# A change to a kernel

A Trainium2 kernel in raw Bass. Each change is traced through the code before it is run; then its result is given, and at the end why.

## The inputs

From the reference program:

~~~python
D_MODEL = 1024
BATCH = 1
SEQ = 256
DEPTH = 2
N_MIXERS = 2
N_META = 16
GRID_W = 64
NA_KH = 8
NA_KW = 16
NA_HEADS = 16
NA_HEAD_DIM = D_MODEL // NA_HEADS
DA_HEADS = 8
DA_HEAD_DIM = D_MODEL // (2 * DA_HEADS)
T5_BUCKETS = 32
T5_MAX_DIST = 128
Q_BLOCK = 128
D_FF = int(math.ceil(8 * D_MODEL / 3 / 128)) * 128
FFN_RES = 0.5
RMS_EPS = 1e-6
N_A_LAYERS = (DEPTH + 1) // 2
N_B_LAYERS = DEPTH // 2
DEPTH_2 = 1
MIX_WIDTH = D_MODEL
ATT_HEADS = 8
ATT_HEAD_DIM = 64
ATT_W = ATT_HEADS * ATT_HEAD_DIM
ROPE_DIM = ATT_HEAD_DIM // 4
ROPE_THETA = 500000.0
MOBA_BLOCK = 256
MOBA_TOPK = 3
Q_BLOCK_2 = 64
MLSTM_HEADS = 4
MLSTM_QK_DIM = 64
MLSTM_V_DIM = 128
ML_QK_W = MLSTM_HEADS * MLSTM_QK_DIM
ML_V_W = MLSTM_HEADS * MLSTM_V_DIM
MLSTM_CHUNK = 64
D_FF_2 = 4 * D_MODEL
EPS = 1e-6
IN_SPLITS = (ATT_W, ATT_W, ATT_W, ML_QK_W, ML_QK_W, ML_V_W, ML_V_W, MLSTM_HEADS, MLSTM_HEADS)
IN_WIDTH = 3 * ATT_W + 2 * ML_QK_W + 2 * ML_V_W + 2 * MLSTM_HEADS
_drawn_inputs = setup_inputs
def setup_inputs(seed=0):
    out = dict(first_inputs(seed))
    for name, value in second_inputs(seed + 1).items():
        if name != "x":
            out[name + "_2"] = value
    return out
def setup_inputs(seed=0):
    import zlib
    import numpy as np
    out = dict(_drawn_inputs(seed))
    spreads = {}
    factors = {'da_subln_g': 3.53,
     'g_mix_pre_2': 3.539,
     'b_igate_2': 64.0,
     'g_mlstm_out_2': 74.02,
     'g_mix_post_2': 16.738,
     'g_mlp_pre_2': 54.027,
     'g_mlp_post_2': 80.216}
    for name, (base, spread) in spreads.items():
        noise = np.random.default_rng([zlib.crc32(name.encode()), seed]).standard_normal(out[name].shape)
        drawn = base * np.exp(spread * noise) if base else spread * noise
        out[name] = __import__('jax').numpy.asarray(drawn.astype(out[name].dtype))
    for name, factor in factors.items():
        out[name] = (out[name] * factor).astype(out[name].dtype)
    return out
~~~

## The kernel

This version passes the check below. Parts that the changes do not touch are left out, as marked.

~~~python
import math
from contextlib import ExitStack
import numpy as np
import concourse.bass as bass
from concourse import mybir
ALU = mybir.AluOpType
ACT = mybir.ActivationFunctionType
AX_X = mybir.AxisListType.X
F32 = mybir.dt.float32
F32R = mybir.dt.float32r
I32 = mybir.dt.int32
P = 128
D = 1024
DC = D // P
NX = 256
NM = 16
NT = NX + NM
FF = 2816
FC = FF // P
# ... lines 20 to 49 left out
NA, DA, MIX, MLP = 1, 4, 6, 7
SHARED_OUT = (DA,)
# ... lines 52 to 63 left out
        self.p0, self.a0, self.panels, self.groups = panel, group, panels, groups
# ... lines 65 to 78 left out
PHASES = phases()
# ... lines 80 to 88 left out
    ph = PHASES[phase_index]
# ... lines 90 to 93 left out
def program(nc, A, out):
    with ExitStack() as ctx:
# ... lines 96 to 118 left out
        sq_sum = sb("sq_sum", [P, 2, NT])
# ... lines 120 to 249 left out
        panel_used = sem("panel_used")
        acc_free = sem("acc_free")
# ... lines 252 to 257 left out
        sq_added = sem("sq_added")
# ... lines 259 to 263 left out
        hidf_ready = sem("hidf_ready")
        hid_hi_ready = sem("hid_hi_ready")
        hid_ready = sem("hid_ready")
# ... lines 267 to 348 left out
        def source(phase_index, i, j):
            k, second = divmod(phase_index, 2)
            k0, nk = parts_of(phase_index)[j]
            if k in (NA, DA, MIX):
                first = {NA: A["na_w_qkv"][0], DA: A["da_w_qkv"][0], MIX: A["w_in_2"][0]}[k]
                last = {NA: A["na_w_o"][0], DA: A["da_w_o"][0], MIX: A["w_out_2"][0]}[k]
# ... lines 355 to 396 left out
        def additions(event):
            return 3 * event
# ... lines 399 to 412 left out
        def _(sp):
# ... lines 414 to 468 left out
            for n, ph in enumerate(PHASES):
                bodies = ph.panels // 4
# ... lines 471 to 512 left out
        def _(pe):
# ... lines 514 to 522 left out
            def panel(n, i, j, free, o, chunks, first, last, rhs_hi, rhs_lo, wait_rhs, halfway=None, at=4, inside=None):
                p = i * 4 + (PHASES[n].p0 + j)
                pe.wait_ge(w_lo_ready, p + 1)
                if free is not None:
                    wait(pe, acc_free, free)
# ... lines 528 to 536 left out
            def last_panel(k_, free, chunks, only, rhs_hi, rhs_lo):
# ... lines 538 to 541 left out
                if free is not None:
                    pe.wait_ge(acc_free, free)
# ... lines 544 to 557 left out
            def shared_chunk(n, base, tokens, k):
                    ph = PHASES[n]
                    pe.wait_ge(x_hi_ready, base + k + 1)
                    for j in range(2):
                        if k == 0:
                            pe.wait_ge(w_lo_ready, ph.p0 + j + 1)
                            pe.wait_ge(acc_free, ph.a0 - 1 + (1 if n == 2 * NA + 2 else j))
# ... lines 565 to 599 left out
            def fourth_panel(k_, tokens):
                ph = PHASES[2 * k_]
                slot = (ph.p0 + 3) % SLOTS
                pe.wait_ge(w_lo_ready, ph.p0 + 4)
                for m, bank in enumerate((aux[:, 3, :], acc[:, 1, 1, :])):
                    if m == 1:
                        pe.wait_ge(acc_free, ph.a0 + 2)
# ... lines 607 to 611 left out
            def ready_heads(k_):
                def ready(k):
                    pe.wait_ge(x_ready, SPLIT_HEADS[k_] + k + 1)
                return ready
            def from_x(k_, tokens, before_panel=None, inside=None, inside_third=None):
                n = 2 * k_
                ph = PHASES[n]
                def one(i, j, free, halfway=None, wait_rhs=lambda k: None, at=4, inside=None):
                    panel(n, i, j, free, banks(n, i, j), range(8), True, True, x_hi[:, :, 0:tokens], x_lo[:, :, 0:tokens],
                          wait_rhs, halfway, at, inside)
                def free(i, j):
                    return i * 4 + (ph.a0 + j - 1)
                sums = lambda: sum_all(k_, tokens)
                if k_ == 0:
                    opening_panel()
                    for j in range(1, 4):
                        one(0, j, None if j == 2 else free(0, j), sums if j == 1 else None, at=6)
                    table_lines()
                else:
                    first_panels(k_, tokens)
                    one(0, 2, ph.a0, sums, at=1)
                    fourth_panel(k_, tokens)
                bodies = ph.panels // 4
                if before_panel is not None:
                    for i in range(1, bodies):
                        for j in range(4):
                            if i == bodies - 1:
# ... lines 639 to 645 stand in the diff
                    one(bodies, j, free(bodies, j))
            def na_turn(c):
                s = mixers[NA]
                if c == 0:
                    pe.wait_ge(s["evicted"], 2)
                    pe.wait_ge(meta_copied, 2)
                if c == 2:
# ... lines 653 to 662 left out
            def from_na_heads():
                n = 2 * NA + 1
                ph = PHASES[n]
                slot = ph.p0 % SLOTS
                pe.wait_ge(w_lo_ready, ph.p0 + 1)
# ... lines 668 to 675 left out
                for j in (1, 2):
                    panel(n, 0, j, ph.a0 + j - 1, out_bank(NA, j), range(8), True, True, x_hi[:, :, 0:NT], x_lo[:, :, 0:NT],
                          lambda k: None)
                last_panel(NA, ph.a0 + 2, range(8), True, x_hi[:, :, 0:NT], x_lo[:, :, 0:NT])
            def from_turning_heads(k_, tokens):
                n = 2 * k_ + 1
                ph = PHASES[n]
                keep_warm(aux[:, 1, :], 10)
                for c in range(8 + 2):
                    if c < 8:
                        turn_head(k_, c, False)
                    if c >= 2:
                        shared_chunk(n, SPLIT_HEADS[k_], tokens, c - 2)
                panel(n, 0, 2, None, banks(n, 0, 2), range(8), True, True, x_hi[:, :, 0:tokens], x_lo[:, :, 0:tokens],
                      lambda k: None)
                last_panel(k_, ph.a0 + 2, range(8), True, x_hi[:, :, 0:tokens], x_lo[:, :, 0:tokens])
            def down(k_, units_before, rhs_hi, rhs_lo, parts, chunks_per_unit):
                n = 2 * k_ + 1
                ph = PHASES[n]
                def ready(k):
                    if k % chunks_per_unit == 0:
                        pe.wait_ge(hid_ready, units_before + k // chunks_per_unit + 1)
                for g in range(4):
                    for j, (k0, nk) in enumerate(parts):
                        if (g, j) == (3, 3):
                            last_panel(k_, None, range(k0, k0 + nk), False, rhs_hi, rhs_lo)
                        else:
                            panel(n, g, j, ph.a0 + g - 1 if j == 0 else None, acc[:, g % 2, :, :], range(k0, k0 + nk), j == 0,
                                  j == 3, rhs_hi, rhs_lo, ready if g == 0 else lambda k: None)
            def row_products(slot, kk, k, t, b, first, last):
# ... lines 706 to 716 left out
            def down_rows(units_before):
                ph = PHASES[2 * MLP + 1]
                for p in range(ph.panels):
                    slot = (ph.p0 + p) % SLOTS
                    last = p == ph.panels - 1
                    pe.wait_ge(w_lo_ready, ph.p0 + p + 1)
                    pe.wait_ge(hid_ready, units_before + p + 1)
                    if last:
                        pe.wait_ge(acc_free, ph.a0)
                        pe.wait_ge(h_scaled, 4 * MLP)
# ... lines 727 to 739 left out
            def sum_all(k_, tokens):
                pe.wait_ge(sq_added, additions(2 * k_) + 3)
                wait(pe, sd_ready, 2 * k_)
                wait(pe, floor_ready, k_)
# ... lines 744 to 747 left out
            def sum_most(k_, tokens):
                pe.wait_ge(sq_added, additions(2 * k_ + 1) + 3)
                pe.wait_ge(sd_ready, 2 * k_ + 1)
                pe.wait_ge(sq_ready, squares_before(2 * k_ + 1) + 4)
                nc.tensor.matmul(ps_post[:, 0:tokens], ones[:, :], sq_sum[:, 0, 0:tokens], start=True, stop=False)
                nc.tensor.matmul(ps_post[:, 0:tokens], ones[:, :], sq[:, 1, 0, 0:tokens], start=False, stop=False)
            def sum_rest(k_, tokens):
                if k_ in SHARED_OUT:
                    pe.wait_ge(acc_free, PHASES[2 * k_ + 1].a0 + 3)
                keep_warm(aux[:, 0, :], 2)
                pe.wait_ge(sq_ready, squares_before(2 * k_ + 1) + 5)
# ... lines 759 to 765 left out
            def turn_values(k, b):
# ... lines 767 to 773 left out
                for c in (2 * b, 2 * b + 1):
# ... lines 775 to 779 left out
                    else:
                        pe.wait_ge(acc_free, ph.a0 + place + 1)
# ... lines 782 to 793 left out
            def mix_queries_turn(q):
                if q == 4:
                    pe.wait_ge(mixers[MIX]["v_copied"], 2)
                    pe.wait_ge(acc_free, PHASES[2 * MIX].a0 + 9)
                    rotate_chunk(0, aux[:, 0, 0:NX])
                    rotate_chunk(1, aux[:, 1, 0:NX])
            def mix_keys_turn(q):
                if q == 4:
                    pe.wait_ge(rope_done, 2)
                    pe.wait_ge(acc_free, PHASES[2 * MIX].a0 + 11)
# ... lines 804 to 813 left out
            def mix_attention():
# ... lines 815 to 818 left out
                for step in range(n + 3):
# ... lines 820 to 827 left out
                    if step in (0, 3, 6, 9):
                        hd = step // 3
                        if hd == 0:
                            pe.wait_ge(acc_free, PHASES[2 * MIX].a0 + 11)
# ... lines 832 to 863 left out
                    if step >= 3:
                        u = step - 3
                        if u == 0:
                            pe.wait_ge(acc_free, PHASES[2 * MIX].a0 + 12)
# ... lines 868 to 896 left out
            def from_mix_heads():
# ... lines 898 to 900 left out
                pe.wait_ge(w_lo_ready, ph.p0 + 1)
# ... lines 902 to 935 left out
            def da_early_scores(q):
                s = mixers[DA]
                if q == 2:
                    pe.wait_ge(s["vm_copied"], 1)
                    pe.wait_ge(acc_free, PHASES[2 * DA].a0 + 9)
# ... lines 941 to 1008 left out
            def da_attention():
                s = mixers[DA]
                for step in range(16 + 3):
                    if step == 3:
                        pe.wait_ge(acc_free, PHASES[2 * DA].a0 + 12)
# ... lines 1014 to 1130 left out
        def _(act):
            def high(n, i, j, piece=0, pieces=1):
                if isinstance(i, int):
                    n, local = next_panel(n, i * 4 + j)
                    i, j = divmod(local, 4)
                ph = PHASES[n]
                slot = (ph.p0 + j) % SLOTS
                size = parts_of(n)[j % 4][1] * CW // pieces
                w = slice(piece * size, piece * size + size)
                if piece == 0:
                    act.wait_ge(raw_full[slot], (i + ((ph.p0 + j) // 4 + 1)) * 16)
                ins = nc.scalar.activation(w_hi[:, slot, w], raw[:, slot, w], ACT.Copy)
                if piece == pieces - 1:
                    ins.then_inc(w_hi_ready, 1)
            def square(event, pair, src, tokens, bias=None):
# ... lines 1146 to 1148 left out
                else:
                    if pair == 3:
                        act.wait_ge(sq_added, additions(event) + 1)
# ... lines 1152 to 1157 left out
            def square_half(k, m):
                tokens = SUBS[k][4]
                if m == 1:
                    ph = PHASES[2 * k + 1]
                    act.wait_ge(panel_used, ph.p0 + ph.panels)
                else:
                    act.wait_ge(half_done, k + 1)
                    act.wait_ge(sq_added, additions(2 * k + 1) + 1)
# ... lines 1166 to 1168 left out
            def load_table(func):
                wait(act, table_loaded, loads[0])
                nc.scalar.activation(warm[:, 1:2], warm[:, 0:1], func).then_inc(table_loaded, 1)
                loads[0] += 1
# ... lines 1173 to 1180 left out
            def deviation_in(k, tokens):
# ... lines 1182 to 1185 left out
                else:
                    act.wait_ge(variance_ready, k)
                    nc.scalar.activation(floor[:, 0:tokens], floor[:, 0:tokens], ACT.Sqrt).then_inc(sd_ready, 1)
# ... lines 1189 to 1202 left out
            def boundary(k):
# ... lines 1204 to 1208 left out
                for c in range(DC):
                    high_part(k + 1, c)
                    if c % 2:
                        high(n, 0, 2, c // 2, 4)
                        square(n, c // 2, h[:, c - 1:c + 1, 0:tokens], tokens)
                high(n, 0, 3)
                deviation_in(k + 1, tokens)
                if k + 1 not in (NA, DA, MIX, MLP):
                    load_table(ACT.Silu)
            def bodies(n, step):
# ... lines 1219 to 1223 left out
                if loop_to > 2:
                    with act.Fori(1, loop_to) as i:
# ... lines 1226 to 1232 left out
            def output_steps(n, k):
                tokens = SUBS[k][4]
                groups_of = PHASES[n].panels // PHASES[n].groups
                last = PHASES[n].panels - 1
                def step(i, j):
                    local = 4 * i + j
                    if local == 1:
                        load_table(ACT.Sqrt)
                    if (local + 1) % groups_of == 0 and local < last and k < MLP:
                        g = local // groups_of
                        act.wait_ge(panel_used, PHASES[n].p0 + local + 1)
                        bias = [gains[:, b:b + 1] for b in range(G_NA_BO + 2 * g, G_NA_BO + 2 * g + 2)] if k == NA else None
# ... lines 1245 to 1254 stand in the diff
                        boundary(k)
                bodies(n, step)
            def mix_attention():
                s = mixers[MIX]
                units = attention_units(MIX)
                n = len(units)
# ... lines 1261 to 1293 left out
            def na_attention(between):
                s = mixers[NA]
                for u in range(4, 32):
                    between(u)
                    if u == 4:
                        act.wait_ge(panel_used, PHASES[2 * NA].p0 + 12)
# ... lines 1300 to 1316 left out
            def da_attention():
                s = mixers[DA]
                def evict(idx):
                    t, hd = divmod(idx, 8)
                    act.wait_ge(s["pv"], idx + 1)
                    wait(act, s["stats"], idx - 7)
                    squares = sq[:, :, :, :].rearrange("p a b n -> p (a b n)")
                    scale = row_recip[:, 2 * idx:2 * idx + 1]
                    nc.scalar.activation(squares[:, P * (idx % 8):P * (idx % 8) + P], acc_flat[:, idx % 4, 0:P],
                                         ACT.Square, scale=scale, accum_out=stat[:, 0, idx:idx + 1]).then_inc(s["stats"], 1)
# ... lines 1327 to 1332 stand in the diff
                        idx = step - 2
                        act.wait_ge(s["turned_copied"], idx + 1)
# ... lines 1335 to 1342 stand in the diff
            def values(k, b):
                s = mixers[k]
                act.wait_ge(s["v_turned"], b + 1)
                src = aux[:, b, :].rearrange("p (c t n) -> p c t n", c=2, t=2)
                dst = v_rows[:, :, 2 * P * b:2 * P * b + 2 * P].rearrange("p t (c n) -> p c t n", c=2)
                if k == MIX:
                    dst = v_ml[:, :, 2 * b - 4:2 * b - 2, 0:P].rearrange("p t c n -> p c t n")
# ... lines 1350 to 1354 left out
            def mix_part(i, j):
# ... lines 1356 to 1362 left out
                if (i, j) == (1, 3):
                    act.wait_ge(acc_free, PHASES[2 * MIX].a0 + 4)
# ... lines 1365 to 1370 left out
                if (i, j) == (2, 3):
                    act.wait_ge(gate_step, 11)
                    nc.scalar.activation(gate[10][:, :], gate[9][:, :], ACT.Exp, scale=-1.0).then_inc(gate_act, 1)
                    high(2 * MIX, i, j + 2)
# ... lines 1375 to 1378 left out
            load_table(ACT.Sqrt)
# ... lines 1380 to 1389 left out
            def split(n, i, j):
                if isinstance(i, int) and i == 0 and j < 2:
                    if n == 0 and j == 0:
                        high(n, 0, 2)
                        high(n, 0, 3)
                        deviation_in(0, NT)
                        load_table(ACT.Silu)
                    if n == 0 and j == 1:
                        tables_in()
                    if n > 0 and j == 0:
                        high(n, 0, 4)
                    return
                if n > 0 and isinstance(i, int) and (i, j) == (0, 2):
                    return
                high(n, i, j + 2)
# ... lines 1405 to 1407 left out
            for k in range(8):
# ... lines 1409 to 1411 left out
                if k in (NA, DA, MIX):
                    s = mixers[k]
                    def step(i, j):
                        if i == 2 and j >= 2:
                            values(k, j)
                        if (i, j) == (0, 0):
                            high(n, 0, 4)
                        if (i, j) not in ((0, 0), (0, 1), (0, 2)) and ((i, j) != (2, 3) or k in SHARED_OUT):
                            high(n, i, j + 2)
                        if (i, j) == (2, 2) and k != MIX:
                            load_table(ACT.Exp)
                        if k == MIX:
                            mix_part(i, j)
                        if (i, j) == (2, 3) and k == NA:
                            for u in range(4):
                                na_exp(u)
                        if (i, j) == (2, 3) and k == DA:
                            da_exp(0)
                            da_exp(1)
                        if k == NA:
                            a = i * 4 + (ph.a0 + j)
                            act.wait_ge(acc_free, a + 1)
                            for m in range(2):
                                col = (2 - i) * 8 + 2 * j + m
                                ins = nc.scalar.activation(
                                    proj[:, col, :], z[:, j % 2, 0, m, :], ACT.Identity,
                                    bias=gains[:, G_NA_BQKV + col:G_NA_BQKV + col + 1])
                            ins.then_inc(s["proj"], 1)
                    bodies(n, step)
                    if k == NA:
# ... lines 1442 to 1447 left out
                        for c in range(8):
                            if c == 2:
                                high(n, 2, 5)
# ... lines 1451 to 1454 left out
                    if k == DA:
                        da_attention()
                        nc.scalar.activation(stat[:, 1, :], stat[:, 0, :], ACT.Sqrt, bias=eps[:, 0:1],
# ... lines 1458 to 1466 left out
                                act.wait_ge(s["o_turned"], q + 1)
                                src = aux[:, c, 0:NX]
                            else:
                                act.wait_ge(ml_gated, q + 1)
                                src = gated[:, c % 2, :]
                            nc.scalar.activation(x_hi[:, c, 0:NX], src, ACT.Copy).then_inc(x_hi_ready, 1)
                    if k in SHARED_OUT:
# ... lines 1474 to 1480 stand in the diff
                            .then_inc(hid_hi_ready, 1)
                    bodies(n, step)
                else:
                    before = ffns.index(k) * FC // 2
                    def step(i, j):
                        split(n, i, j)
                        a, u, unit = i * 4 + (ph.a0 + j), j // 2, i * 2 + (before + j // 2)
                        if j % 2 == 0:
                            act.wait_ge(acc_free, a + 1)
                            nc.scalar.activation(z[:, u, 0, :, 0:tokens], z[:, u, 0, :, 0:tokens], ACT.Silu)\
                                .then_inc(silu_ready, 1)
                        else:
                            act.wait_ge(hidf_ready, unit + 1)
                            nc.scalar.activation(hid_hi[:, bass.ds(i * 4 + (j // 2) * 2, 2), 0:tokens],
                                                 z[:, u, 1, :, 0:tokens], ACT.Copy).then_inc(hid_hi_ready, 1)
                    bodies(n, step)
                output_steps(n + 1, k)
            for t in range(2):
# ... lines 1499 to 1506 left out
                nc.scalar.activation(stat[:, 2, t:t + 1], stat[:, 0, 2 * t + 1:2 * t + 2], ACT.Sqrt,
                                     bias=stat[:, 1, t:t + 1], scale=1.0 / D).then_inc(row_sd, 1)
        @block.vector
        def _(dve):
            def low(n, i, j):
                if isinstance(i, int):
                    n, local = next_panel(n, i * 4 + j)
                    i, j = divmod(local, 4)
                ph = PHASES[n]
                slot = (ph.p0 + j) % SLOTS
                w = slice(0, parts_of(n)[j % 4][1] * CW)
                dve.wait_ge(w_hi_ready, i * 4 + (ph.p0 + j + 1))
                nc.vector.tensor_tensor(w_lo[:, slot, w], raw[:, slot, w], w_hi[:, slot, w].bitcast(F32), ALU.subtract)\
                    .then_inc(w_lo_ready, 1)
# ... lines 1521 to 1530 left out
            def add_squares(event, pair, tokens):
                dve.wait_ge(sq_ready, squares_before(event) + pair + 1)
                wait(dve, sq_added, additions(event) + pair - 1)
                nc.vector.tensor_tensor(sq_sum[:, :, 0:tokens], sq_sum[:, :, 0:tokens], sq[:, pair % 2, :, 0:tokens],
                                        ALU.add).then_inc(sq_added, 1)
# ... lines 1536 to 1550 left out
            def residual(k):
# ... lines 1552 to 1555 left out
                ins.then_inc(acc_free, 1)
# ... lines 1557 to 1563 left out
                for q in range(1, 4):
# ... lines 1565 to 1567 left out
                    if q == 3:
                        dve.wait_ge(acc_free, PHASES[2 * k + 1].a0 + 4)
# ... lines 1570 to 1580 left out
            def variance(k, tokens):
                dve.wait_ge(sum_ready, 2 * k + 1)
                dve.wait_ge(floor_ready, k)
                nc.vector.scalar_tensor_tensor(out=floor[:, 0:tokens], in0=ps_sum[:, 0:tokens], scalar=1.0 / D,
                                               in1=floor[:, 0:tokens], op0=ALU.mult, op1=ALU.add).then_inc(variance_ready, 1)
# ... lines 1586 to 1597 left out
            def first_step(i, j):
                return isinstance(i, int) and i == 0 and j == 0
            def split(n, i, j):
                if isinstance(i, int) and i == 0 and j < 3:
                    if n == 0 and j == 0:
                        low(n, 0, 2)
                        low(n, 0, 3)
                    if j == (1 if n > 0 else 2):
                        low(n, 0, 4)
                    return
                low(n, i, j + 2)
            def sum_first(n, i, j, tokens):
                if first_step(i, j):
                    if n == 0:
                        for pair in range(1, 4):
                            add_squares(0, pair, tokens)
                    split(n, i, j)
                    if n > 0:
                        variance(n // 2, tokens)
                    reciprocal(n // 2, tokens)
            def spread(event, tokens, count=2):
                return rstd[:, event, 0:tokens].unsqueeze(1).broadcast_to([P, count, tokens])
            def evacuate(n, i, j, tokens, dst, p, factor=None):
                dve.wait_ge(panel_used, p + 1)
                if n > 0 and isinstance(i, int) and (i, j) == (0, 3):
                    nc.vector.tensor_tensor(dst[:, 0, :], aux[:, 3, 0:tokens], rstd[:, 0, 0:tokens], ALU.mult)
                    nc.vector.tensor_tensor(dst[:, 1, :], acc[:, 1, 1, 0:tokens], rstd[:, 0, 0:tokens], ALU.mult)\
                        .then_inc(acc_free, 1)
                    return
                src = banks(n, i, j)[:, :, 0:tokens]
                if factor is None:
                    ins = nc.vector.tensor_tensor(dst, src, spread(0, tokens), ALU.mult)
                else:
                    ins = nc.vector.scalar_tensor_tensor(out=dst, in0=src, scalar=factor, in1=spread(0, tokens),
                                                         op0=ALU.mult, op1=ALU.mult)
                ins.then_inc(acc_free, 1)
            def bodies(n, step):
# ... lines 1635 to 1641 left out
                if loop_to > 2:
                    with dve.Fori(1, loop_to) as i:
# ... lines 1644 to 1650 left out
            def output_steps(n, k):
                ph = PHASES[n]
                tokens = SUBS[k][4]
                groups_of = ph.panels // ph.groups
                last = ph.panels - 1
                def step(i, j):
                    local = 4 * i + j
                    if (local + 1) % groups_of == 0 and local < last and k < MLP:
                        g = local // groups_of
                        dve.wait_ge(sq_ready, squares_before(2 * k + 1) + g + 1)
# ... lines 1661 to 1672 stand in the diff
                        mask_bias((4, 6, 9, 11).index(local))
                    if k > 0 and k not in (NA, DA, MIX) and 4 <= local < 9:
                        unscale_h(k, local - 4)
                    if local == last and k < MLP:
                        residual(k)
                bodies(n, step)
            def mask_bias(g):
                dve.wait_ge(bias_full[g], 16 * 16)
                dve.wait_ge(mask_full, 16 * 3)
                for hd in range(4 * g, 4 * g + 4):
                    b = na_bias[:, hd, :, NM:NT].rearrange("p t (y x) -> p t y x", y=4)
                    nc.vector.tensor_tensor(b, b, na_mask[:, :].unsqueeze(1).unsqueeze(1).broadcast_to([P, 2, 4, GRID_W]),
                                            ALU.add).then_inc(masked, 2)
# ... lines 1686 to 1691 left out
            def mix_attention():
# ... lines 1693 to 1698 left out
                for u in range(n + 1):
                    if u < n:
# ... lines 1701 to 1703 left out
                        nc.vector.tensor_tensor_reduce(
                            out=logits[:, u % 2, 0:w], in0=aux[:, u % 2, 0:w], in1=bias, scale=-1.0,
                            scalar=3e38, op0=ALU.add, op1=ALU.min, accum_out=neg_max[:, u:u + 1])\
                            .then_inc(s["logits"], 1)
                    if u in (0, 3, 6, 9):
                        hd = u // 3
                        dve.wait_ge(ml_mm, hd + 1)
                        nc.vector.tensor_tensor(ex[:, hd % 2, 0:NX], rows_[:, 0:NX], causal_t[:, :], ALU.add)
                        nc.vector.tensor_tensor(ex[:, hd % 2, NX:3 * P], rows_[:, P:NX], causal_t[:, 0:P], ALU.add)\
                            .then_inc(ml_logw, 1)
                    if u == 1:
                        evacuate(2 * MIX, 2, 3, NX, proj[:, 6:8, 0:NX], PHASES[2 * MIX].p0 + 11)
# ... lines 1716 to 1728 left out
                    if u == 12:
# ... lines 1730 to 1746 left out
                        nc.vector.tensor_scalar(root[:, 0, :], stat[:, 3, 0:8], EPS, None, ALU.add).then_inc(ml_norm, 1)
# ... lines 1748 to 1751 left out
                        nc.vector.tensor_scalar(root[:, 2, :].bitcast(I32), root[:, 1, :].bitcast(I32), -1, 0x5f3759df,
                                                ALU.mult, ALU.add).then_inc(ml_norm, 1)
                    if u == 13:
                        dve.wait_ge(ml_norm, 9)
                        for turn in range(3):
# ... lines 1757 to 1761 left out
                            nc.vector.tensor_scalar(root[:, 1, :], root[:, 3, :], 1.5, None, ALU.add).then_inc(ml_root, 1)
# ... lines 1763 to 1773 left out
            def low_half(half):
                n, local = next_panel(2 * MIX, 13)
# ... lines 1776 to 1778 left out
                dve.wait_ge(w_hi_ready, PHASES[n].p0 + local + 1)
# ... lines 1780 to 1795 left out
            def na_logits(u):
# ... lines 1797 to 1799 left out
                nc.vector.tensor_tensor_reduce(
                    out=logits[:, u % 2, :], in0=aux[:, u % 2, 0:NT], in1=attention_units(NA)[u][3], scale=-1.0,
                    scalar=3e38, op0=ALU.add, op1=ALU.min, accum_out=neg_max[:, u:u + 1]).then_inc(s["logits"], 1)
            def da_logits(u):
# ... lines 1804 to 1807 left out
                nc.vector.tensor_tensor_reduce(
                    out=logits[:, u % 2, :], in0=aux[:, u % 2, 0:NT], in1=bias, scale=-1.0,
                    scalar=3e38, op0=ALU.add, op1=ALU.min, accum_out=neg_max[:, u:u + 1]).then_inc(s["logits"], 1)
# ... lines 1811 to 1831 left out
            def da_attention():
# ... lines 1833 to 1843 left out
                def mix(idx):
# ... lines 1845 to 1847 left out
                    nc.vector.scalar_tensor_tensor(
                        out=da_mix[:, idx % 2, :], in0=da_probs[:, (u + 1) % 4, :], scalar=row_recip[:, u + 1:u + 2],
                        in1=da_probs[:, u % 4, :], op0=ALU.mult, op1=ALU.add).then_inc(s["mixed"], 1)
# ... lines 1851 to 1891 left out
            def mix_part(i, j):
                if (i, j) == (0, 2):
# ... lines 1894 to 1907 left out
                    for nn, cc in enumerate((c1, c2, c3)):
                        nc.vector.scalar_tensor_tensor(out=angle[:, :], in0=turns[:, :], scalar=-cc, in1=angle[:, :],
                                                       op0=ALU.mult, op1=ALU.add).then_inc(rope_turns, 1)
# ... lines 1911 to 1917 left out
                    nc.vector.tensor_scalar(turns[:, :], turns[:, :], math.pi / 2, None, ALU.add).then_inc(rope_step, 1)
# ... lines 1919 to 1937 left out
                if (i, j) == (2, 1):
# ... lines 1939 to 1952 left out
                    nc.vector.tensor_tensor(gate[9][:, :], gate[5][:, :], gate[4][:, :], ALU.add).then_inc(gate_step, 1)
# ... lines 1954 to 1982 left out
            def constants():
# ... lines 1984 to 1998 left out
                for m in range(2):
                    nc.vector.tensor_tensor_reduce(
                        out=lam_in[:, 2 * m, :], in0=lam_in[:, 2 * m, :], in1=lam_in[:, 2 * m + 1, :], scale=1.0,
                        scalar=0.0, op0=ALU.mult, op1=ALU.add, accum_out=lam[:, m:m + 1]).then_inc(lam_step, 1)
                dve.wait_ge(gains_ready, 2)
            ffns = [0, 2, 3, 5]
            for k in range(8):
# ... lines 2006 to 2008 left out
                if k in (NA, DA, MIX):
                    s = mixers[k]
                    def step(i, j):
                        p, a = i * 4 + (ph.p0 + j), i * 4 + (ph.a0 + j)
                        queries = i == 2 and (k != MIX or j < 2)
                        if k == NA:
                            wait(dve, s["proj"], 4 * i + j - 1)
                            dst = z[:, j % 2, 0, :, 0:tokens]
                        else:
                            dst = proj[:, 8 * (2 - i) + 2 * j:8 * (2 - i) + 2 * j + 2, 0:tokens]
                        sum_first(n, i, j, tokens)
                        if i == 2 and j < 2:
                            values(k, j)
                        if (i, j) == (2, 3) and k == NA:
                            dve.wait_ge(masked, 32)
                            dve.wait_ge(s["proj"], 11)
                            for u in range(4):
                                na_logits(u)
                        if (i, j) == (2, 3) and k == DA:
                            dve.wait_ge(lam_exp, 3)
                            dve.wait_ge(da_bias_full, 16 * 16)
                            for u in range(4):
                                da_logits(u)
                        if (i, j) == (2, 3) and k == MIX:
                            rope_chunk(4, aux[:, 0, 0:NX], 3)
                            rope_chunk(5, aux[:, 1, 0:NX], 4)
                            dve.wait_ge(cols_turned, 1)
                            nc.vector.tensor_copy(r_col[:, :, :].rearrange("p a b -> p (a b)"), aux[:, 2, 0:8])
                            nc.vector.tensor_copy(floor_col[:, :, :].rearrange("p a b -> p (a b)"), aux[:, 2, 8:16])\
                                .then_inc(cols_copied, 1)
                        if (i, j) == (2, 3) and k in SHARED_OUT:
                            split(n, i, j)
                        if (i, j) != (2, 3) or k != MIX:
                            evacuate(n, i, j, tokens, dst, p, SCALE if queries else None)
                        if (i, j) == (2, 2) and k == MIX:
                            dve.wait_ge(rope_sin, 2)
                            rope_chunk(0, aux[:, 0, 0:NX], 1)
                            rope_chunk(1, aux[:, 1, 0:NX], 2)
                        if not first_step(i, j) and (i, j) != (2, 3):
                            split(n, i, j)
                        if (i, j) >= (0, 3) and (i, j) <= (1, 3):
                            unscale_h(k, 4 * i + j - 3)
                        if k == MIX:
                            mix_part(i, j)
# ... lines 2053 to 2130 left out
                        mix_low(6)
                        mix_gate(7)
                        mix_low(7)
                        for c in range(4):
                            mix_low(c)
                    if k in SHARED_OUT:
                        low(n + 1, 0, 2)
# ... lines 2138 to 2162 stand in the diff
                    def step(i, j):
                        p, a = i * 4 + (ph.p0 + j), i * 4 + (ph.a0 + j)
                        u, unit = j // 2, i * 2 + (before + j // 2)
                        sum_first(n, i, j, tokens)
                        evacuate(n, i, j, tokens, z[:, u, j % 2, :, 0:tokens], p)
                        if not first_step(i, j):
                            split(n, i, j)
                        if j % 2:
                            dve.wait_ge(silu_ready, unit + 1)
                            dve.wait_ge(acc_free, a + 1)
                            up = z[:, u, 1, :, 0:tokens]
                            nc.vector.tensor_tensor(up, up, z[:, u, 0, :, 0:tokens], ALU.mult).then_inc(hidf_ready, 1)
                            dve.wait_ge(hid_hi_ready, unit + 1)
                            dst = bass.ds(i * 4 + (j // 2) * 2, 2)
                            nc.vector.tensor_tensor(hid_lo[:, dst, 0:tokens], up, hid_hi[:, dst, 0:tokens].bitcast(F32),
                                                    ALU.subtract).then_inc(hid_ready, 1)
                    bodies(n, step)
# ... lines 2180 to 2183 left out
            for t in range(2):
                for b in range(2):
                    q = 2 * t + b
                    half = slice(512 * b, 512 * b + 512)
                    if b == 1:
                        nc.vector.tensor_scalar(stat[:, 1, t:t + 1], stat[:, 0, 2 * t:2 * t + 1], 1.0 / D, EPS,
                                                ALU.mult, ALU.add).then_inc(row_bias, 1)
# ... lines 2191 to 2198 left out
                for b in range(2):
                    half = slice(512 * b, 512 * b + 512)
                    nc.vector.scalar_tensor_tensor(out=out_rows[:, t, half], in0=scaled_rows[:, t, half],
                                                   scalar=stat[:, 3, t:t + 1], in1=acc_flat[:, 2 * t + b, :],
                                                   op0=ALU.mult, op1=ALU.add).then_inc(out_copied, 1)
        @block.gpsimd
        def _(pool):
            def add_squares(event, tokens):
                for pair in range(1, 3):
                    pool.wait_ge(sq_ready, squares_before(event) + pair + 1)
                    wait(pool, sq_added, additions(event) + pair - 1)
                    nc.gpsimd.tensor_tensor(sq_sum[:, :, 0:tokens], sq_sum[:, :, 0:tokens],
                                            sq[:, pair % 2, :, 0:tokens], ALU.add).then_inc(sq_added, 1)
                pool.wait_ge(sq_added, additions(event) + 2)
                nc.gpsimd.tensor_tensor(sq_sum[:, 0, 0:tokens], sq_sum[:, 0, 0:tokens], sq_sum[:, 1, 0:tokens],
                                        ALU.add).then_inc(sq_added, 1)
            for k in range(8):
# ... lines 2216 to 2224 left out
                if k == MIX:
# ... lines 2226 to 2236 left out
                    for c in cos_order:
                        if c in (0, 4):
                            pool.wait_ge(acc_free, PHASES[2 * k].a0 + (9 if c == 0 else 11))
                        if c == 2:
                            pool.wait_ge(panel_used, PHASES[2 * k].p0 + 12)
                        if c == 6:
# ... lines 2243 to 2249 stand in the diff
    n = np.abs(rel)
    nf = np.maximum(n, 1).astype(np.float32)
    large = 8 + (np.log(nf / np.float32(8)) / np.float32(math.log(16)) * np.float32(8)).astype(np.int32)
    large = np.minimum(large, 15)
    return np.where(rel > 0, 16, 0) + np.where(n < 8, n, large)
def shape_constants():
# ... lines 2256 to 2284 left out
def kernel(**inputs):
# ... lines 2286 to 2291 left out
    A = {name: nc.dram_tensor(f"in_{name}", a.shape, mybir.dt.from_np(a.dtype), kind="ExternalInput").ap()
# ... lines 2293 to 2297 left out
~~~

## The check

Each version is built for the chip and then run in the instruction-level simulator with its race detector on. The run must end, and the outputs must be finite and agree with the reference within bounds. A version can fail by a data race, a semaphore race, a deadlock, NaN or inf, wrong values, a read of memory that it has not written, or a refusal by the build. The simulator fills memory that was never written with NaN and refuses most reads of bytes that still belong to an earlier tile. The race detector takes semaphore waits and drains, with what follows from them, as order. Queue order serves between TensorE's matmuls and transposes, except in the row-tile case below; on another engine it does not order a compute instruction's write after an earlier compute instruction's read, whatever the distance. It also counts as data races, when nothing orders them, two engines on one PSUM bank and 32-partition quadrant, reads included; two matmuls from different row tiles of one tiling mode into one bank and quadrant; and two Pool instructions in which different Q7 cores both read or both write the same 16 partitions, the cores being counted from each operand's start partition. A wait on an engine's compute instruction covers its earlier compute instructions. Most reads of SBUF or PSUM bytes last written under another tensor's name are refused, padding included.

## Change 1, to the kernel above

~~~diff
--- before.py
+++ after.py
@@ -639,7 +639,10 @@
                                 before_panel(j)
                             one(i, j, free(i, j), inside={(2, 2): inside_third, (2, 3): inside}.get((i, j)))
                 elif bodies > 1:
-                    with pe.Fori(1, bodies) as i:
+                    if k_ == MLP:
+                        for j in range(4):
+                            one(1, j, free(1, j) if j else ph.a0 + 2)
+                    with pe.Fori(2 if k_ == MLP else 1, bodies) as i:
                         for j in range(4):
                             one(i, j, free(i, j))
                 for j in range(ph.panels % 4):
@@ -1245,10 +1248,12 @@
                         square(2 * k + 1, g, banks(n, 0, g)[:, :, 0:tokens] if k in SHARED_OUT else out_bank(k, g)[:, :, 0:tokens], tokens, bias)
                     if local <= last - 2 and (k not in SHARED_OUT or local > 0):
                         high(n, i, j + 2)
-                    if local == last - 2 and k < MLP:
+                    if local == last - 2 and k < MLP and k not in SHARED_OUT:
                         high(n, i, j + 3)
                         if k not in (NA, DA, MIX):
                             high(n, i, j + 4)
+                    if local == last - 1 and k in SHARED_OUT:
+                        high(n, i, j + 2)
                     if local == last - 1 and k in (NA, DA, MIX):
                         high(n, i, j + 3)
                     if local == last and k < MLP:
@@ -1327,6 +1332,8 @@
                     nc.scalar.activation(o_rows[:, t, P * hd:P * hd + P], acc_flat[:, idx % 4, 0:P], ACT.Copy,
                                          scale=scale).then_inc(s["evicted"], 1)
                 for step in range(16 + 4):
+                    if step == 17:
+                        load_table(ACT.Sqrt)
                     if 2 <= step < 16:
                         da_exp(step)
                     if 2 <= step < 18:
@@ -1335,8 +1342,6 @@
                         wait(act, s["pv"], idx - 1)
                         nc.scalar.activation(da_turned[0:NM, idx % 2, 2 * P:3 * P], aux[0:NM, 2 + idx % 2, 2 * P:3 * P],
                                              ACT.Copy).then_inc(s["turned_rest"], 1)
-                    if step == 18:
-                        load_table(ACT.Sqrt)
                     if step >= 4:
                         evict(step - 4)
                 act.wait_ge(s["stats"], 16)
@@ -1474,7 +1479,10 @@
                         high(n + 1, 0, 2)
                 elif k == MLP:
                     def step(i, j):
-                        split(n, i, j)
+                        if not (isinstance(i, int) and i == 0 and j == 3):
+                            split(n, i, j)
+                        if isinstance(i, int) and i == 0 and j == 2:
+                            high(n, 0, 5)
                         u = i * 4 + (j + 4 * FC // 2)
                         act.wait_ge(hidf_ready, u + 1)
                         nc.scalar.activation(mlp_hi[:, bass.ds(i * 8 + 2 * j, 2), :], z[:, j % 2, 1, :, 0:NX], ACT.Copy)\
@@ -1661,12 +1669,20 @@
                         for m in range(2):
                             ins = scaled_y(k, 2 * g + m, (banks(n, 0, g) if k in SHARED_OUT else out_bank(k, g))[:, m, 0:tokens], tokens)
                         ins.then_inc(acc_free, 1)
+                        if k in SHARED_OUT and g > 0:
+                            add_squares(2 * k + 1, g, tokens)
+                        if k in SHARED_OUT and g == 2:
+                            dve.wait_ge(sq_added, additions(2 * k + 1) + 2)
+                            nc.vector.tensor_tensor(sq_sum[:, 0, 0:tokens], sq_sum[:, 0, 0:tokens], sq_sum[:, 1, 0:tokens],
+                                                    ALU.add).then_inc(sq_added, 1)
                     if local <= last - 2 and (k not in SHARED_OUT or local > 0):
                         low(n, i, j + 2)
-                    if local == last - 2 and k < MLP:
+                    if local == last - 2 and k < MLP and k not in SHARED_OUT:
                         low(n, i, j + 3)
                         if k not in (NA, DA, MIX):
                             low(n, i, j + 4)
+                    if local == last - 1 and k in SHARED_OUT:
+                        low(n, i, j + 2)
                     if local == last - 1 and k in (NA, DA, MIX):
                         low(n, i, j + 3)
                     if k == 0 and local in (4, 6, 9, 11):
@@ -2138,25 +2154,43 @@
                     elif k == NA:
                         low(n, 2, 5)
                 elif k == MLP:
-                    def step(i, j):
-                        p, a = i * 4 + (ph.p0 + j), i * 4 + (ph.a0 + j)
-                        u = i * 4 + (j + 4 * FC // 2)
-                        sum_first(n, i, j, tokens)
-                        if first_step(i, j):
-                            for two in range(2):
-                                evacuate(n, i, two, tokens, z[:, two, 0, :, 0:NX], p + two)
-                        elif not (isinstance(i, int) and (i, j) == (0, 1)):
-                            evacuate(n, i, j, tokens, z[:, j % 2, 0, :, 0:NX], p)
-                        if not first_step(i, j):
-                            split(n, i, j)
-                        dve.wait_ge(acc_free, a + 1)
+                    def relu_squared(i, j):
+                        dve.wait_ge(acc_free, i * 4 + (ph.a0 + j) + 1)
                         zz = z[:, j % 2, 0, :, 0:NX]
                         nc.vector.scalar_tensor_tensor(out=z[:, j % 2, 1, :, 0:NX], in0=zz, scalar=0.0, in1=zz,
                                                        op0=ALU.max, op1=ALU.mult).then_inc(hidf_ready, 1)
-                        dve.wait_ge(hid_hi_ready, u + 1)
+                    def hidden_low(i, j):
+                        dve.wait_ge(hid_hi_ready, i * 4 + (j + 4 * FC // 2) + 1)
                         dst = bass.ds(i * 8 + 2 * j, 2)
                         nc.vector.tensor_tensor(mlp_lo[:, dst, :], z[:, j % 2, 1, :, 0:NX], mlp_hi[:, dst, :].bitcast(F32),
                                                 ALU.subtract).then_inc(hid_ready, 1)
+                    def opening(j):
+                        if j == 0:
+                            sum_first(n, 0, 0, tokens)
+                            for two in range(2):
+                                evacuate(n, 0, two, tokens, z[:, two, 0, :, 0:NX], ph.p0 + two)
+                            relu_squared(0, 0)
+                            low(n, 0, 4)
+                            relu_squared(0, 1)
+                            for two in range(2):
+                                dve.wait_ge(hidf_ready, 4 * FC // 2 + two + 1)
+                                evacuate(n, 0, 2 + two, tokens, z[:, two, 0, :, 0:NX], ph.p0 + 2 + two)
+                            hidden_low(0, 0)
+                            hidden_low(0, 1)
+                        elif j == 1:
+                            low(n, 0, 5)
+                        else:
+                            dve.wait_ge(hid_ready, 4 * FC // 2 + j - 1)
+                            relu_squared(0, j)
+                            hidden_low(0, j)
+                    def step(i, j):
+                        if isinstance(i, int) and i == 0:
+                            opening(j)
+                            return
+                        evacuate(n, i, j, tokens, z[:, j % 2, 0, :, 0:NX], i * 4 + (ph.p0 + j))
+                        split(n, i, j)
+                        relu_squared(i, j)
+                        hidden_low(i, j)
                     bodies(n, step)
                 else:
                     before = ffns.index(k) * FC // 2
@@ -2243,7 +2277,7 @@
                             pool.wait_ge(acc_free, PHASES[2 * k].a0 + 12)
                         dst = cos_first[:, c // 4 * 2 + c % 4, :] if c % 4 < 2 else cosined[:, c, :]
                         nc.gpsimd.tensor_tensor(dst, proj[:, c, 0:NX], cosine[:, :], ALU.mult).then_inc(rope_cos, 1)
-                if k < MLP:
+                if k < MLP and k not in SHARED_OUT:
                     add_squares(2 * k + 1, SUBS[k][4])
 def t5_buckets():
     rel = np.arange(-(NT - 1), NX)
~~~

### Trace

1. The diff, hunk by hunk.
   - PE, MLP phase n=14: panels (1,0) to (1,3) are unrolled. (1,0) waits `acc_free` for `ph.a0 + 2` instead of a0+3, and `Fori` starts at 2.
   - ACT `output_steps` for DA: one `high` moves from local 1 to local 2.
   - ACT `da_attention`: `load_table(ACT.Sqrt)` moves from step 18 to the head of step 17.
   - ACT MLP step: `high(n, 0, 5)` moves from (0,3) to (0,2).
   - DVE `output_steps` for DA: `add_squares` and the folding add on `sq_sum` are new, and one `low` moves.
   - DVE MLP: body 0 is rewritten as `opening(j)`, touching z, mlp_lo, `hidf_ready`, `hid_ready` and `acc_free`.
   - Pool: `add_squares` is skipped for DA.

2. Can PE panel (1,0) overwrite a bank still being read? Line `pe.wait_ge(acc_free, ph.a0 - 1 + (... else j))` lets shared panel 0 start with the last earlier panel not yet evacuated and makes panel 1 wait for it, which fits panel 0 in acc[:,0] and panel 1 in acc[:,1]. `fourth_panel` writes aux[:,3] and acc[:,1,1], the latter after a0+2, so panel 1 holds acc[:,1,1]. Panel 2 waits only a0, before panel 0 is evacuated, so it must be outside both pairs. The body of `banks` is left out. With the alternating pair, (1,0) lands in acc[:,0], whose reader is the evacuation of panel 0. That is done at a0+1, and a0+2 exceeds it. (1,1) waits free(1,1)=a0+4, meaning panel 3, the last reader of acc[:,1,1], is done.

3. PE loop counts: MLP has 16 panels (4096 columns, two chunks of 128 each), so bodies=4. The unrolled body is i=1 and `Fori(2, 4)` gives 2 and 3. Each panel is issued once. (2,0) waits 8+a0-1=a0+7, so panel 6, the earlier user of that pair, is evacuated.

4. DA weights, n=9, last=3. ACT before: local 1 gave panels 3 and 4, local 2 gave 5. After: local 1 gives j+2=3; local 2 gives j+2=4, then j+3=5. Order and total are equal. DVE makes the same move. The last DA panel needs `w_lo_ready` p0+4, given by `low(n,0,3)` at local 1, whose ACT half is also at local 1 after `square` g=1. That square waits for panel 1 only, so no cycle arises.

5. DA squares on DVE, event 9, additions=27.
   - g=1: `sq_ready` +2 covers pair 0 in sq_sum and pair 1 in sq[:,1]; `sq_added` 27; the add makes 28.
   - g=2: `sq_ready` +3, `sq_added` 28; the add of sq[:,0] makes 29. Then `dve.wait_ge(sq_added, ... + 2)` =29, and the fold makes 30.
   - `sum_most` waits 30. `square_half` m=0 waits 28 before replacing the pair 1 buffer.
   All three increments that Pool made are replaced.

6. Does moving the adds close a cycle? DVE at local 2 waits for ACT's third square, which needs panel 2 from PE. Panel 2 needs weights prepared before the phase. PE then waits for 30 only around the last panel. ACT does not need DVE's local 2 result before its own third square. Nothing waits backwards.

7. Could `sq_added` be met by mixed increments? Pool's next adds are event 11, guarded by `sq_ready` for that event and a wait for 33, which needs event 10 finished. Event 9 and the following event 10 are not reachable by Pool any more. Pool's omitted lines for k=4 are not judged.

8. ACT table: `da_exp` runs for steps 2 to 15, so no Exp follows step 17. The remaining evictions use Square and Copy. The Trainium skill's activation page says cheap functions are in every set, naming copy, and the back end places loads before activations that need them. `load_table` keeps its own wait and count.

9. DVE MLP `opening(0)`, base 4*FC//2=44. Evacuations 0 and 1 give a0+1 and a0+2. `relu_squared(0,0)` waits a0+1, reads z[:,0,0], writes z[:,0,1], and makes `hidf_ready` 45. `low(n,0,4)` needs ACT's `high(n,0,4)`, issued first in its step (0,0). relu (0,1) makes 46.
   Then `hidf_ready` 45 precedes evacuation 2 into z[:,0,0], and 46 precedes evacuation 3 into z[:,1,0]. Both reads that would be overwritten are finished. PE can produce panel 3, since a0+2 was already posted and its `w_lo` predates the phase.

10. `hidden_low(0,0)` waits `hid_hi_ready` 45 and makes `hid_ready` 45; (0,1) makes 46. In `opening(2)`, the wait for 44+1=45 puts relu (0,2)'s write of z[:,0,1] after hidden_low(0,0), which itself waited for ACT's read. In `opening(3)`, 46 does the same for z[:,1,1]. relu (0,2) and (0,3) also wait a0+3 and a0+4 for their inputs. `sum_first` still comes before the first evacuation; its `split` at (0,0) returns without a `low` for n>0.

11. ACT and DVE weight handshake: ACT (0,1) needs only hidf 46, then (0,2) issues `high(n,0,5)` before waiting for 47. DVE `opening(1)` waits w_hi p0+6 through `low(n,0,5)`, then `opening(2)` makes 47. Had the `high` remained at (0,3), this would cycle; here it is early enough. Slot reuse needs panel 1 consumed, which PE has done. ACT (0,3) skips `split`, so panel 5 is not prepared twice; (1,0) gives panel 6.

12. Later steps: may evacuation (1,0) overwrite z[:,0,0] while relu (0,2) reads it? hidden_low(0,2) waited hid_hi 47, which ACT posts after hidf 47. May relu (1,0) overwrite z[:,0,1] while hidden_low(0,2) reads it? It waits acc_free a0+5 from evacuation (1,0), issued later than that read, and a wait on an engine's compute instruction covers its earlier compute instructions. Middle (2,1) and last (3,3) repeat this: (3,3) waits a0+16 and hid_hi 60. `hid_ready` reaches 60, the 16 units `down_rows` needs.

13. Weighing: no suspicion led to a failure. The riskiest access is panel (1,0)'s matmul at a0+2 while panels 2 and 3 are unevacuated. It is closed by panel 0 having left its pair by a0+1, with only the omitted `banks` body uncertain. The z reuse is closed by the two new waits on `hidf_ready` and `hid_ready`. The forecast is a pass.

Verdict before the run: it passes the check (chance of passing: 88 in 100).

### Result

The version passed the check.

## Why change 1 passed

A near version failed with a data race:

~~~text
RaceCondition: Single-core race (core 0)
WRITE(z_56) without proper synchronization with prior op READ(z_56) which is DVE instruction #1121, but this WRITE is only synchronized with DVE instructions through #1120.
Prior Instruction I-13667 : DVE TensorScalarPtr wait:S[acc_free]>=153 out=[dt.float32@z_56_set+544:[[2176, 128], [272, 2], [1, 256]]] in=[dt.float32@z_56_set:[[2176, 128], [272, 2], [1, 256]], 0, dt.float32@z_56_set:[[2176, 128], [272, 2], [1, 256]]] op0=AluOpType.max reverse0=False op1=AluOpType.mult reverse1=False apply_transpose=False is_tensor_scalar_addr=False is_scalar_tensor_tensor=True is_tensor_tensor_scan=False negate_second_output=False  update:S[hidf_ready]++1
[cut]
~~~

From that version to this one:

~~~diff
--- before.py
+++ after.py
@@ -2174,4 +2174,5 @@
                             relu_squared(0, 1)
                             for two in range(2):
+                                dve.wait_ge(hidf_ready, 4 * FC // 2 + two + 1)
                                 evacuate(n, 0, 2 + two, tokens, z[:, two, 0, :, 0:NX], ph.p0 + 2 + two)
                             hidden_low(0, 0)
@@ -2180,4 +2181,5 @@
                             low(n, 0, 5)
                         else:
+                            dve.wait_ge(hid_ready, 4 * FC // 2 + j - 1)
                             relu_squared(0, j)
                             hidden_low(0, j)
~~~

The tightest place is the reuse of `z` in `opening(0)`. `relu_squared(0, 0)` reads `z[:, 0, 0]`, and the third evacuation soon writes the same bytes from the same engine. The check's rule decides: outside TensorE, queue order does not order a compute instruction's write after an earlier compute instruction's read.

The near version lacked `dve.wait_ge(hidf_ready, 4 * FC // 2 + two + 1)`. Its message names a DVE read of `z_56` waiting on `S[acc_free]>=153`, writing at offset 544 and incrementing `hidf_ready`. That fits `relu_squared(0, 0)`, since 544 is one `[2, 272]` block. The write was ordered only through #1120, one instruction short. The writer is likely the evacuation for `two` = 0, since the message does not name it. With `FC` = 22 the new waits are for 45 and 46, which the two relu instructions post.

The second added line, `dve.wait_ge(hid_ready, 4 * FC // 2 + j - 1)`, waits for 45 and 46. It orders `relu_squared(0, 2)` and `(0, 3)`, which overwrite `z[:, 0, 1]` and `z[:, 1, 1]`, after the reads in `hidden_low(0, 0)` and `(0, 1)`. `acc_free` a0+3 and a0+4 cannot do this, because those evacuations are issued before the reads. A version without only this line was not run.

On a chip. No chip run of this version is shown, and a pass in the simulator leaves that open.

The trace in hindsight. The forecast was right. Steps 9 and 10 decided it: they found both reuses of `z` and closed them with `hidf_ready` 45 and 46 and `hid_ready` 45 and 46. Step 12 rightly needs no such wait in later bodies, where the `hid_hi_ready` and `acc_free` waits cover the earlier reads.

Step 2 rests on the left-out body of `banks`, step 5 on the left-out lines of `square_half` for its buffer, and step 11 on the left-out `SLOTS`. The pass settles in the simulator the bank doubt about panel (1,0) at `ph.a0 + 2`.

To carry over. When a VectorE sequence over alternating buffers is reordered so that evacuations run ahead, check for each overwrite that a wait covers the last read of those bytes, even on the same engine, and that its count was not already posted before that read.
